# A transformer block with state-space, selected-attention, gating and per-layer-embedding branches

A Trainium2 kernel in Tile, and a series of changes to it. Each change is traced through the code, then its result is given.

The kernel streams its weights as 256 units; each unit is loaded by sync-queue DMA into a `raw` tile and split into a high part by ScalarE and a low part by VectorE, and TensorE then runs three matmuls per product. Results gather in PSUM tiles of the pools `pm`, `pa` and `psm`, and `defer` places most evacuations of the units' results zero to six steps after the last matmul. Longer side work (the first norm, the state-space part, attention) is written as generators that `pump` advances between units. Large buffers share the single-slot tags `S1` to `S7`, `XH`, `XL` and `kb`, and each slot passes on when the earlier tile's last access is done. Dependencies come from tile accesses; between steps 12 and 172 VectorE and ScalarE are also held to program order by `tc.manual_schedule`.

## The inputs

The reference program's inputs, by name, type and shape:

~~~text
x: float32 [1, 256, 2048]
p: float32 [1, 1, 256, 256]
g_mix: float32 [1, 2048]
w_in: float32 [1, 2048, 8272]
g_q: float32 [1, 512]
w_uq: float32 [1, 512, 1024]
w_uq_idx: float32 [1, 512, 1024]
g_kidx: float32 [1, 64]
a_re: float32 [1, 64, 64]
a_im: float32 [1, 64, 64]
log_dt: float32 [1, 64]
b_re: float32 [1, 64, 64, 16]
b_im: float32 [1, 64, 64, 16]
c_re: float32 [1, 64, 16, 64]
c_im: float32 [1, 64, 16, 64]
d_skip: float32 [1, 1024]
w_glu: float32 [1, 1024, 2048]
w_ssm_out: float32 [1, 1024, 2048]
w_attn_out: float32 [1, 1024, 2048]
w_o: float32 [1, 2048, 2048]
g_ple: float32 [1, 2048]
w_ple_gate: float32 [1, 2048, 2048]
w_ple: float32 [1, 256, 2048]
g_ple_post: float32 [1, 2048]
g_final: float32 [2048]
~~~

## The kernel

This version passes the check below. Parts that the changes do not touch are left out, as marked.

~~~python
import math
from contextlib import ExitStack
import concourse.bass as bass
import concourse.tile as tile
from concourse import mybir
from concourse.masks import make_identity
from concourse._compat import with_exitstack
F32 = mybir.dt.float32
F32R = mybir.dt.float32r
I32 = mybir.dt.int32
AF = mybir.ActivationFunctionType
ALU = mybir.AluOpType
AX = mybir.AxisListType
PSUM = bass.MemoryType.PSUM
DRAM = bass.MemoryType.DRAM
P = 128
T = 256
D = 2048
KT = 16
EPS = 1e-6
FILL = -3.0e38
MARK = -3.4028234663852886e38
NEG = -1.0e30
MAGIC = 12582912.0
VW = 336
GA1 = 3
NC = 4
CW = 512
OFF = 16
FIXED = (12, 172)
NWARM = 30
BUDGET = 1.3
TRLAG = 2
LASTU = 8
C_U, C_ZS, C_CQ, C_K, C_V, C_ZA, C_KI, C_GS, C_GA = 0, 1024, 2048, 2560, 2816, 3072, 4096, 4176, 6224
G_MIX, G_Q, G_PLE, G_DSK, G_KIDX = 0, 16, 20, 36, 44
N_GAIN = 45
@with_exitstack
def block_kernel(ctx: ExitStack, tc: tile.TileContext, A: dict, out: bass.AP):
    nc = tc.nc
    V, S, G, PE = nc.vector, nc.scalar, nc.gpsimd, nc.tensor
    TT, STT = nc.vector.tensor_tensor, nc.vector.scalar_tensor_tensor
    cp = ctx.enter_context(tc.tile_pool(name="cp", bufs=1))
    wp = ctx.enter_context(tc.tile_pool(name="wp", bufs=4))
    ev = ctx.enter_context(tc.tile_pool(name="ev", bufs=2))
    dp = ctx.enter_context(tc.tile_pool(name="dp", bufs=1, space=DRAM))
    pm = ctx.enter_context(tc.tile_pool(name="pm", bufs=3, space=PSUM))
    pa = ctx.enter_context(tc.tile_pool(name="pa", bufs=2, space=PSUM))
    psm = ctx.enter_context(tc.tile_pool(name="psm", bufs=1, space=PSUM))
    uid = [0]
    def nm(s):
        uid[0] += 1
        return f"{s}_{uid[0]}"
    def slot(tag, shape, dt=F32):
        return cp.tile(shape, dt, tag=tag, name=nm(tag))
    def const(s, shape, dt=F32):
        return cp.tile(shape, dt, tag=s, name=s)
    def etmp(tag, shape=(P, T), dt=F32, bufs=2):
        return ev.tile(list(shape), dt, tag=tag, name=nm(tag), bufs=bufs)
    def main_ps():
        return pm.tile([P, 512], F32, tag="main", name=nm("main"))
    def aux_ps():
        return pa.tile([P, 2, 512], F32, tag="aux", name=nm("aux"))
    def small_ps():
        return psm.tile([P, 512], F32, tag="small", name=nm("small"))
    NCH = A["wts"].shape[0]
    raws = {}
    dma_next = [0]
    chunks = []
    def issue_unit(between=None):
        n = dma_next[0]
        if n >= len(units):
            return
        c, h, cols = units[n][:3]
        kind, idx = chunks[c]
        r = wp.tile([P, 1024], F32, tag="raw", name=nm("raw"), bufs=5)
        src = (A["wts"][idx] if kind == "w" else A["wvk"][idx])[:, h * cols:(h + 1) * cols]
        q = 2 if between else 1
        for i in range(q):
            s = slice(i * cols // q, (i + 1) * cols // q)
            nc.sync.dma_start(r[:, s], src[:, s])
            if between and i == 0:
                between()
        raws[n] = r
        dma_next[0] += 1
    warm = cp.tile([P, T], mybir.dt.bfloat16, tag="rowA", name="warm")
    V.memset(warm, 0.0)
    wps = main_ps()
    gains = const("gains", [P, N_GAIN])
    xT = slot("S1", [P, KT, T])
    sabc = const("sabc", [P, 3, 32])
    def first_loads():
        def xload(q, k, n):
            q.dma_start(xT[:, k:k + n, :], A["xT"][:, k:k + n, :])
        nc.scalar.dma_start(gains, A["gains"])
        xload(nc.scalar, 0, 2)
        issue_unit(lambda: xload(nc.sync, 2, 2))
        xload(nc.sync, 4, 4)
        issue_unit()
        xload(nc.sync, 8, 4)
        xload(nc.sync, 12, 4)
        for i in range(3):
            issue_unit()
        nc.sync.dma_start(sabc, A["sabc"])
    def gcol(base, i, p0=0, p1=P):
        return gains[p0:p1, base + i:base + i + 1]
    ident = const("ident", [P, P])
    make_identity(nc, ident)
    ones = const("ones", [P, 2])
    V.memset(ones, 1.0)
    mhalf = const("mhalf", [P, 2])
    V.memset(mhalf, -0.5)
    first = const("first", [P, 2])
    def mm(o, l, r, start=True, stop=True, **kw):
        PE.matmul(o, l, r, start=start, stop=stop, **kw)
    def mm3(o, wh, wl, ah, al, start, stop):
        mm(o, wh, ah, start=start, stop=False)
        mm(o, wh, al, start=False, stop=False)
        mm(o, wl, ah, start=False, stop=stop)
    def transpose(o, i, idn):
        PE.matmul(o, i, idn, is_transpose=True)
    def rstd_cols(sq, n, denom, tag, more=None):
        v = (ev if tag == "rcq" else cp).tile([P, 2], F32, tag=tag + "_v", name=tag + "_v", bufs=1)
        if more is None:
            ps = small_ps()
            for t in range(2):
                mm(ps[:, 2 * t:2 * t + 2], sq[:n, t * P:(t + 1) * P], ones[:n, :])
            ss = ps[:, 0:4:2]
        else:
            ps = aux_ps()
            for m in (sq, more):
                for t in range(2):
                    mm(ps[:, t, 0:2], m[:n, t * P:(t + 1) * P], ones[:n, :], start=m is sq, stop=m is more)
            ss = ps[:, :, 0]
        V.tensor_scalar(v, ss, 1.0 / denom, EPS, ALU.mult, ALU.add)
        col = (ev if tag == "rcq" else cp).tile([P, 2], F32, tag=tag + "_c", name=tag + "_c", bufs=1)
        G.tensor_tensor(col, v, mhalf, ALU.pow)
        return col
    slots = {"row1": "rowA", "rowcq": "rowB"}
    def row_gen(sq, denom, tag, row):
        yield ("lag", 1)
        col = rstd_cols(sq, P, denom, tag)
        yield ("lag", 1)
        R[row] = row_of(col, row)
    def row_of(col, tag):
        ps = small_ps()
        for t in range(2):
            mm(ps[:, t * P:(t + 1) * P], col[:, t:t + 1].to_broadcast([P, P]), ident)
        row = cp.tile([P, T], F32, tag=slots[tag], name=tag)
        S.copy(row, ps[:, :T])
        return row
    units = []
    deferred = []
    step = [0]
    def defer(n, fn):
        deferred.append((step[0] + n, fn))
    def run_deferred(flush=False):
        while True:
            due = [d for d in deferred if flush or d[0] <= step[0]]
            if not due:
                return
            for d in due:
                deferred.remove(d)
            for d in due:
                d[1]()
    threads = []
    credit = [0.0]
    def spawn(gen, lag=0):
        t = [gen, step[0] + lag, False]
        threads.append(t)
        return t
    def spawn_first(gen):
        t = spawn(gen)
        threads.insert(0, threads.pop())
        return t
    def advance(t):
        try:
            r = next(t[0])
        except StopIteration:
            t[2] = True
            threads.remove(t)
            return 0.0
        if isinstance(r, tuple):
            t[1] = step[0] + r[1]
            return 0.0
        return r
    def pump(budget):
        credit[0] = min(credit[0] + budget, 3.0)
        while credit[0] > 0:
            ready = [t for t in threads if t[1] <= step[0]]
            if not ready:
                return
            credit[0] -= advance(ready[0])
    def drain(t):
        while not t[2]:
            advance(t)
    his, los = {}, {}
    R = {}
    def unit_tile(tag, u):
        j = u - (len(units) - LASTU)
        if 0 <= j < LASTU - 4:
            if j == 0:
                R[tag + "x"] = slot("S2" if tag == "hi" else "S3", [P, LASTU - 4, 1024], F32R)
            return R[tag + "x"][:, j, :]
        return wp.tile([P, 1024], F32R, tag=tag, name=nm(tag))
    def unit_hi(u):
        if u >= len(units):
            return
        cols = units[u][2]
        hi = unit_tile("hi", u)
        src = raws[u][:, :cols]
        q = 2 if u < 3 else 1
        for i in range(q):
            o = slice(i * cols // q, (i + 1) * cols // q)
            S.copy(hi[:, o], src[:, o])
        his[u] = hi
    def unit_lo(u):
        if u >= len(units):
            return
        cols = units[u][2]
        lo = unit_tile("lo", u)
        src = raws.pop(u)
        q = 2 if u < 3 else 1
        for i in range(q):
            o = slice(i * cols // q, (i + 1) * cols // q)
            TT(lo[:, o], src[:, o], his[u][:, o].bitcast(F32), ALU.subtract)
        los[u] = lo
    def add_chunk(u0, u1, cols=1024, idx=None):
        c = len(chunks)
        if idx is None:
            n = sum(1 for k in chunks if k[0] == "w")
            chunks.append(("w", n))
        else:
            chunks.append(("v", idx))
        units.append((c, 0, cols) + u0)
        units.append((c, 1, cols) + u1)
    def flush():
        run_deferred(True)
    def block_k16(act, evac, need=None, need1=None, M=P, acc=None, late=1, split=False):
        st = {}
        def go(h, hi, lo):
            ah, al = act()
            if h == 0:
                st["ps"] = (acc or main_ps)()
            ps = st["ps"]
            if split:
                for i, (w, a) in enumerate(((hi, ah), (lo, ah), (hi, al))):
                    for k in range(8):
                        kt = 8 * h + k
                        mm(ps[:M, :T], w[:, k * M:(k + 1) * M], a[:, kt, :], start=kt == 0 and i == 0,
                           stop=kt == 15 and i == 2)
            for k in range(0 if split else 8):
                kt = 8 * h + k
                mm3(ps[:M, :T], hi[:, k * M:(k + 1) * M], lo[:, k * M:(k + 1) * M], ah[:, kt, :], al[:, kt, :],
                    kt == 0, kt == 15)
            if h == 1:
                defer(late, lambda: evac(ps))
        return (lambda hi, lo: go(0, hi, lo), need), (lambda hi, lo: go(1, hi, lo), need1)
    def weave():
        units[-3], units[-2] = units[-2], units[-3]
    def block_tm(act, kts, evac, needs=None, aux=False):
        st = {}
        n = kts // 2
        def go(i, hi, lo):
            ah, al = act()
            if i == 0 and aux:
                ps = aux_ps()
                st["ps"] = [ps[:, 0, :], ps[:, 1, :]]
            elif i == 0:
                st["ps"] = [main_ps(), None]
            for h in range(2):
                if st["ps"][h] is None:
                    st["ps"][h] = main_ps()
                ps = st["ps"][h]
                hs = slice(h * P, (h + 1) * P)
                for k in range(2):
                    kt = 2 * i + k
                    w = slice(k * CW, (k + 1) * CW)
                    mm(ps, ah[:, kt, hs], hi[:, w], start=kt == 0, stop=False)
                    mm(ps, ah[:, kt, hs], lo[:, w], start=False, stop=False)
                    mm(ps, al[:, kt, hs], hi[:, w], start=False, stop=kt == kts - 1)
                if i == n - 1:
                    defer(h, lambda h=h, ps=ps: evac(h, ps))
        return [(lambda hi, lo, i=i: go(i, hi, lo), (needs or {}).get(i)) for i in range(n)]
    def add_tm(us):
        if len(us) == 1:
            us = us + [None]
        for a, b in zip(us[::2], us[1::2]):
            add_chunk(a, b)
    def block_small(act, kts, nblk, evacs, need=None):
        def go(hi, lo):
            ah, al = act()
            for b in range(nblk):
                ps = main_ps()
                for kt in range(kts):
                    o = (b * kts + kt) * P
                    mm3(ps[:, :T], hi[:, o:o + P], lo[:, o:o + P], ah[:, kt, :], al[:, kt, :], kt == 0, kt == kts - 1)
                defer(1, lambda ps=ps, e=evacs[b]: e(ps))
        return (go, need)
    def hilo(ap):
        return ap[:, 0], ap[:, 1]
    zs_d = dp.tile([8, P, T], F32, tag="zs_d", name="zs_d")
    za_d = dp.tile([8, P, T], F32, tag="za_d", name="za_d")
    gs_d = dp.tile([NC, 2, P, CW], F32, tag="gs_d", name="gs_d")
    ga_d = dp.tile([NC, 2, P, CW], F32, tag="ga_d", name="ga_d")
    def big_slot(tag, off=0):
        t = slot(tag, [P, KT * T + OFF], F32R)
        return t[:, off:off + KT * T].rearrange("p (k t) -> p k t", t=T)
    xgh = big_slot("XH")
    for t in ("sp_dt", "sp_mag", "sp_x"):
        const(t, [P, 32])
# ... lines 312 to 314 left out
    xsq = slot("S2", [P, KT, T])
    def xhi(ks):
        for k in ks:
            S.activation(xgh[:, k, :], xT[:, k, :], AF.Copy, scale=gcol(G_MIX, k))
    def xlo(ks):
        for k in ks:
            STT(xgl[:, k, :], xT[:, k, :], gcol(G_MIX, k), xgh[:, k, :].bitcast(F32), ALU.mult, ALU.subtract)
    def xnorm_gen():
        for h in range(2):
            S.activation(xsq[:, 8 * h:8 * h + 8, :], xT[:, 8 * h:8 * h + 8, :], AF.Square)
            yield 0.0
            yield ("lag", 1)
        for n in (8, 4, 2, 1):
            TT(xsq[:, 0:n, :], xsq[:, 0:n, :], xsq[:, n:2 * n, :], ALU.add)
            yield 1.0
        yield ("lag", 1)
        R["col1"] = rstd_cols(xsq[:, 0, :], P, D, "r1")
        yield ("lag", 1)
        R["row1"] = row_of(R["col1"], "row1")
    def xact():
        return xgh, xgl
    u = slot("S5", [P, 8, T])
    def ev_u(nb):
        def f(ps):
            drain(R["xnorm"])
            TT(u[:, nb, :].rearrange("p (r j m) -> p r j m", r=2, j=4),
               ps[:, :T].rearrange("p (m j r) -> p r j m", j=4, r=2),
               R["row1"].rearrange("p (m j r) -> p r j m", j=4, r=2), ALU.mult)
            if nb == 7:
                R["s5"] = spawn(s5_gen(), 1)
        return f
    ua = {}
    def first_acc(nb):
        def f():
            if nb == 0:
                ua["ps"] = aux_ps()
            return ua["ps"][:, nb, :]
        return f
    for nb in range(8):
        add_chunk(*block_k16(xact, ev_u(nb), acc=first_acc(nb) if nb < 2 else None,
                             late=(6, 5, 3, 2)[nb] if nb < 4 else 1, split=nb < 2))
        if nb == 1:
            weave()
    def ev_act(fn, dst, nb):
        def f(ps):
            t = etmp("t", bufs=9)
            TT(t, ps[:, :T], R["row1"], ALU.mult)
            def g():
                s = etmp("big", (P, CW), bufs=4)[:, :T]
                S.activation(s, t, fn)
                nc.scalar.dma_start(dst[nb], s)
            defer(1, g)
        return f
    def ev_gate(dst, nb):
        def f(h, ps):
            s = etmp("big", (P, CW), bufs=4)
            S.activation(s, ps, AF.Sigmoid, scale=R["col1"][:, h:h + 1])
            nc.scalar.dma_start(dst[nb, h], s)
        return f
    def ev_cq(nb):
        def f(ps):
            if nb == 0:
                R["cq"] = slot("S6", [P, 2, 4, T], F32R)
                R["cqacc"] = etmp("acc", bufs=1)
            t = etmp("t", bufs=9)
            TT(t, ps[:, :T], R["row1"], ALU.mult)
            hl = R["cq"]
            s = R["cqacc"] if nb == 0 else etmp("t", bufs=9)
            def a():
                S.activation(hl[:, 0, nb, :], t, AF.Copy, scale=gcol(G_Q, nb))
                S.activation(s, t, AF.Square)
            def g():
                STT(hl[:, 1, nb, :], t, gcol(G_Q, nb), hl[:, 0, nb, :].bitcast(F32), ALU.mult, ALU.subtract)
                if nb:
                    TT(R["cqacc"], R["cqacc"], s, ALU.add)
                if nb == 3:
                    R["cqt"] = spawn_first(row_gen(R["cqacc"], 512, "rcq", "rowcq"))
            defer(1, a)
            defer(2, g)
        return f
    ki = const("ki", [P, T])
    wtok = const("wtok", [P, 2, 16])
    def ev_k(nb):
        def f(ps):
            if nb == 0:
                R["kv"] = slot("kb", [P, 2, 2, T])
            TT(R["kv"][:, 0, nb, :], ps[:, :T], R["row1"], ALU.mult)
        return f
    vst = {}
    def ki_gen():
# ... lines 405 to 409 left out
        V.tensor_scalar(var, ssq, 1.0 / 64, EPS, ALU.mult, ALU.add)
        G.tensor_tensor(rk, var, mhalf, ALU.pow)
        V.tensor_scalar(wtok, kis[:, :, 64:80], 0.03125, None, ALU.mult)
        yield ("lag", 1)
# ... lines 414 to 419 left out
        for t in range(2):
            transpose(ps[:, t * P:(t + 1) * P], kin[:, t, :], ident)
        S.activation(ki, ps[:, :T], AF.Copy, scale=gcol(G_KIDX, 0))
    def vunit(i):
        def go(hi, lo):
            if i == 0:
                vst["ps"] = [main_ps(), main_ps()]
            for k in range(2):
                kt = 2 * i + k
                w = slice(k * VW, (k + 1) * VW)
                for t in range(2):
                    ps = vst["ps"][t][:, :VW]
                    ts_ = slice(t * P, (t + 1) * P)
                    mm(ps, xgh[:, kt, ts_], hi[:, w], start=kt == 0, stop=False)
                    mm(ps, xgh[:, kt, ts_], lo[:, w], start=False, stop=False)
                    mm(ps, xgl[:, kt, ts_], hi[:, w], start=False, stop=kt == 15)
            if i == 7:
                def e():
                    vst["kis"] = etmp("kis", (P, 2, 80), bufs=1)
                    vst["kin"] = etmp("kin", (P, 2, P), bufs=1)
                    for n in ("ssq", "var", "rk"):
                        vst[n] = etmp("k" + n, (P, 2), bufs=1)
                    for t in range(2):
                        c1 = R["col1"][:, t:t + 1]
                        V.tensor_scalar(vst["kis"][:, t, :], vst["ps"][t][:, 256:VW], c1, None, ALU.mult)
                        S.activation(R["kv"][:, 1, t, :], vst["ps"][t][:, :256], AF.Copy, scale=c1)
                    R["kit"] = spawn_first(ki_gen())
                defer(1, e)
        return (go, None)
    def ev_q(i):
        def f(ps):
            if i == 0:
                drain(R["cqt"])
                R["qq"] = slot("S2", [P, 16, T])
            TT(R["qq"][:, i, :], ps[:, :T], R["rowcq"], ALU.mult)
            if i == 15:
                R["attn"] = spawn(attn_gen(), 1)
        return f
    def ev_glu(nb):
        st = {}
        def fb(ps):
            st["b"] = etmp("t", bufs=9)
            S.activation(st["b"], ps[:, :T], AF.Sigmoid)
            st["z"] = etmp("zld", bufs=2)
            nc.sync.dma_start(st["z"], zs_d[nb])
        def fa(ps):
            if nb == 0:
                R["ys"] = slot("S3", [P, 2, 8, T], F32R)
            hl = R["ys"]
            t = etmp("t", bufs=9)
            TT(t, ps[:, :T], st["b"], ALU.mult)
            y = etmp("t", bufs=9)
            TT(y, t, st["z"], ALU.mult)
            defer(1, lambda: S.copy(hl[:, 0, nb, :], y))
            defer(2, lambda: TT(hl[:, 1, nb, :], y, hl[:, 0, nb, :].bitcast(F32), ALU.subtract))
        return [fb, fa]
    def ccol(nb):
        return slice(nb * CW, (nb + 1) * CW)
    def gate_load(src, nb):
        for h in range(2):
            g = etmp("big", (P, CW), bufs=4)
            nc.sync.dma_start(g, src[nb, h])
            R.setdefault("gld", {})[nb, h] = g
    def ring():
        R["ring"] = slot("S4", [P, 4, CW])
        R["ri"] = 0
    def tmp():
        R["ri"] += 1
        return R["ring"][:, R["ri"] % 4, :]
    def ev_sso(nb):
        def f(h, ps):
            if nb == 0 and h == 0:
                R["os"] = slot("S1", [P, 2, D])
            g = R["gld"].pop((nb, h))
            TT(R["os"][:, h, ccol(nb)], ps, g, ALU.mult)
        return f
    def to_channels(src, nb, done):
        ps = aux_ps()
        for h in range(2):
            for b in range(4):
                o = (b % 2) * T + h * P
                transpose(ps[:, b // 2, o:o + P], src[:, h, nb * CW + b * P:nb * CW + (b + 1) * P], ident)
        done(ps.rearrange("p a (b t) -> p (a b) t", b=2))
    def ev_ao(nb):
        def tr(ps):
            r = slice(4 * nb, 4 * nb + 4)
            S.copy(R["mh"][:, r, :], ps)
            TT(R["ml"][:, r, :], ps, R["mh"][:, r, :].bitcast(F32), ALU.subtract)
        def f(h, ps):
            if nb == 0 and h == 0:
                R["mh"] = slot("S2", [P, KT, T], F32R)
                R["ml"] = slot("S3", [P, KT, T], F32R)
                ring()
            g = R["gld"].pop((nb, h))
            t = tmp()
            TT(t, ps, g, ALU.mult)
            o = R["os"][:, h, ccol(nb)]
            TT(o, t, o, ALU.add)
            if h == 1:
                defer(TRLAG, lambda: to_channels(R["os"], nb, tr))
        return f
    def ev_o(nb):
        def tr(ps):
            for b in range(4):
                k = 4 * nb + b
                S.activation(R["x2h"][:, k, :], ps[:, b, :], AF.Copy, scale=gcol(G_PLE, k))
            for b in range(4):
                k = 4 * nb + b
                STT(R["x2l"][:, k, :], ps[:, b, :], gcol(G_PLE, k), R["x2h"][:, k, :].bitcast(F32),
                    ALU.mult, ALU.subtract)
        def f(h, ps):
            if nb == 0 and h == 0:
                R["x2"] = slot("S1", [P, 2, D])
                R["x2h"] = big_slot("XH", OFF)
                R["x2l"] = big_slot("XL", OFF)
                R["sq2"] = const("sq2", [P, 2, NC])
            x2 = R["x2"][:, h, ccol(nb)]
            TT(x2, ps, R["gld"].pop((nb, h)), ALU.add)
            S.activation(tmp(), x2, AF.Square, accum_out=R["sq2"][:, h, nb:nb + 1])
            if h == 1:
                defer(TRLAG, lambda: to_channels(R["x2"], nb, tr))
                if nb == NC - 1:
                    defer(1, lambda: R.__setitem__("r2", rstd_tok(R["sq2"], D, "r2")))
        return f
    def rstd_tok(sq, denom, tag):
        tile = (lambda n: etmp(n, (P, 2), bufs=1)) if tag == "r2" else (lambda n: const(n, [P, 2]))
        v = tile(tag + "_v")
        V.tensor_reduce(v, sq, AX.X, ALU.add)
        V.tensor_scalar(v, v, 1.0 / denom, EPS, ALU.mult, ALU.add)
        c = tile(tag + "_c")
        G.tensor_tensor(c, v, mhalf, ALU.pow)
        return c
    def pg_part(ps, h, c, j, late=0, final=False):
        x2 = R["x2"][:, h, c]
        n = c.stop - c.start
        s = tmp()[:, :n]
        S.activation(s, ps[:, :n], AF.Sigmoid, scale=R["r2"][:, h:h + 1])
        def g():
            TT(s, s, R["e"][:, h, c], ALU.mult)
            TT(x2, x2, s, ALU.add)
            S.activation(s, x2, AF.Square, accum_out=R["sq3"][:, h, j:j + 1])
            if not final:
                TT(x2, x2, R["gfin"][:, c], ALU.mult)
        defer(late, g)
    def ev_pg(nb):
        def f(h, ps):
            if nb == 0 and h == 0:
                R["sq3"] = const("sq3", [P, 2, NC + 1])
                V.memset(R["sq3"], 0.0)
            pg_part(ps, h, ccol(nb), nb, 0 if nb == NC - 1 else 1)
        return f
    last = []
    def last_half0():
        ev = ev_pg(NC - 1)
        def go(i, hi, lo):
            last.append((hi, lo))
            if i == 0:
                R["ps0"] = main_ps()
            last_mm(R["ps0"], 0, i, slice(0, CW))
            if i == LASTU - 1:
                defer(0, lambda: ev(0, R["ps0"]))
        return [(lambda hi, lo, i=i: go(i, hi, lo), None) for i in range(LASTU)]
    def last_mm(ps, h, i, c):
        hi, lo = last[i]
        ah, al = R["x2h"], R["x2l"]
        n = c.stop - c.start
        hs = slice(h * P, (h + 1) * P)
        for k in range(2):
            kt = 2 * i + k
            w = slice(k * CW + c.start, k * CW + c.stop)
            mm(ps[:, :n], ah[:, kt, hs], hi[:, w], start=kt == 0, stop=False)
            mm(ps[:, :n], ah[:, kt, hs], lo[:, w], start=False, stop=False)
            mm(ps[:, :n], al[:, kt, hs], hi[:, w], start=False, stop=kt == KT - 1)
    def half_sum(h):
        v = etmp(f"r3v{h}", (P, 2), bufs=1)
        V.tensor_reduce(v[:, 0:1], R["sq3"][:, h, :NC], AX.X, ALU.add)
        V.tensor_scalar(v[:, 0:1], v[:, 0:1], 1.0 / D, EPS, ALU.mult, ALU.add)
        return v
    def finish_half(h):
        v = half_sum(h) if h == 0 else R["s3"]
        if h:
            V.tensor_scalar(v[:, 0:1], R["sq3"][:, h, NC:NC + 1], 1.0 / D, v[:, 0:1], ALU.mult, ALU.add)
        G.tensor_tensor(v[:, 1:2], v[:, 0:1], mhalf[:, 0:1], ALU.pow)
        for q in range(4):
            o = R["x2"][:, h, ccol(q)]
            if q == 0:
                S.activation(o, o, AF.Copy, scale=v[:, 1:2])
            elif h and q == 3:
                V.tensor_scalar(o[:, :T], o[:, :T], v[:, 1:2], None, ALU.mult)
                STT(o[:, T:], o[:, T:], v[:, 1:2], R["gfin"][:, 3 * CW + T:], ALU.mult, ALU.mult)
            else:
                V.tensor_scalar(o, o, v[:, 1:2], None, ALU.mult)
            (nc.scalar if h and q % 3 == 0 else nc.sync).dma_start(out[h, :, ccol(q)], o)
    sm = {}
    def st_(name, shape=(P, 32), dt=F32):
        t = cp.tile(list(shape), dt, tag="sp_" + name, name="sp_" + name)
        sm[name] = t
        return t
# ... lines 618 to 632 left out
    NPOW = 7
# ... lines 634 to 636 left out
        def tt(o, a, b, op):
            V.tensor_tensor(o, a, b, op)
# ... lines 639 to 685 left out
        def cmul(i, xr, xi, yr, yi):
            t0, t1 = st_("er"), st_("eq")
            tt = TT
            tt(t0, xi, yi, ALU.mult)
            tt(t1, xr, yr, ALU.mult)
            tt(pre[:, i], t1, t0, ALU.subtract)
            tt(t0, xr, yi, ALU.mult)
            tt(t1, xi, yr, ALU.mult)
            tt(psi[:, i, 1], t1, t0, ALU.add)
            V.tensor_scalar(psi[:, i, 0], psi[:, i, 1], -1.0, None, ALU.mult)
# ... lines 696 to 700 left out
    def bc(ap, n):
        return ap.unsqueeze(-1).to_broadcast(list(ap.shape) + [n])
    def s5_tables():
        yield from s5_small()
        ab, f = R["abar"], R["f"]
        for t in ("sqe", "sq2"):
            const(t, [P, 2, NC])
        const("sq3", [P, 2, NC + 1])
        slot("S4", [P, 8, T])
        slot("S6", [P, 8, T])
        big_slot("S7")
        slot("S3", [P, KT, T])
        bp = slot("S4", [P, 2, 32, 32])
        nc.sync.dma_start(bp, A["sb"])
        ct = slot("S3", [P, 2, 2, 32, 32])
        nc.sync.dma_start(ct[:, 0, 0], A["sc"][:, 0])
        ci = slot("S7", [P, 2, 32, 32])
        nc.sync.dma_start(ci[:, 0], A["sc"][:, 1])
        yield 0.0
        bb = slot("S1", [P, 2, 32, 2, 32])
        def cmul_v(o, xr, xi, yr, yi, op):
            TT(o, xr, bc(yr, 32), ALU.mult)
            yield 1.14
            TT(ci[:, 1], xi, bc(yi, 32), ALU.mult)
            yield 1.14
            TT(o, o, ci[:, 1], op)
            yield 1.14
        br, bi = bp[:, 0], bp[:, 1]
        Br, Bi = bb[:, 0, :, 1, :], bb[:, 1, :, 1, :]
        abr, abi, nabi = ab[:, 0], ab[:, 1], ab[:, 2]
        yield from cmul_v(Br, br, bi, f[:, 0], f[:, 1], ALU.subtract)
        yield from cmul_v(Bi, bi, br, f[:, 0], f[:, 1], ALU.add)
        yield from cmul_v(bb[:, 0, :, 0, :], Br, Bi, abr, abi, ALU.subtract)
        yield from cmul_v(bb[:, 1, :, 0, :], Bi, Br, abr, abi, ALU.add)
        S.activation(ct[:, 1, 0], ci[:, 0], AF.Copy, scale=-1.0)
        R["ct"] = ct
        R["s5b"] = spawn_first(s5_states(bb))
        yield from cmul_v(ct[:, 0, 1], ct[:, 0, 0], ci[:, 0], abr, abi, ALU.subtract)
        yield from cmul_v(ct[:, 1, 1], ct[:, 0, 0], ct[:, 1, 0], nabi, abr, ALU.add)
        yield from s5_powers()
    def s5_states(bb):
# ... lines 742 to 774 left out
        for hf in range(2):
            E = slot("S1" if hf else "S7", [P, 2, 16, P])
# ... lines 777 to 791 left out
    def s5_gen():
# ... lines 793 to 799 left out
        W = slot("S4", [P, 2, 2, 16, 32])
        for hf in range(2):
            while "E" not in R or len(R["E"]) <= hf:
                yield ("lag", 1)
            E = R["E"][hf]
# ... lines 805 to 822 left out
            Z = E5[:, :, :, 3, :].rearrange("p c t (a b) -> p c t a b", b=4)
# ... lines 824 to 872 left out
    def attn_gen():
# ... lines 874 to 880 left out
        for qt in (1, 0):
# ... lines 882 to 884 left out
            for g in range(4):
# ... lines 886 to 893 left out
                for i in range(2):
                    for par in range(2):
# ... lines 896 to 900 left out
                        yield 0.4
            G.affine_select(out=score, in_=score, pattern=[[-1, n]], compare_op=ALU.is_ge, fill=FILL,
                            base=qt * P, channel_multiplier=1)
            yield ("lag", 1)
            for r in range(8):
# ... lines 906 to 908 left out
                yield 0.85
            G.affine_select(out=score, in_=score, pattern=[[-1, n]], compare_op=ALU.is_ge, fill=FILL,
                            base=qt * P, channel_multiplier=1)
            yield ("lag", 1)
            V.tensor_scalar(score, score, MARK, NEG, ALU.not_equal, ALU.mult)
            yield 0.3
            L = L1 if qt else L0
            mx = etmp(f"mx{qt}", (P, 8), bufs=1)
            sums = etmp(f"sums{qt}", (P, 8), bufs=1)
            for g in range(2):
                ps = aux_ps()
                for i in range(4):
                    mm(ps[:, i // 2, (i % 2) * n:(i % 2 + 1) * n], qq[:, 4 * g + i, qs], kT[:, g, :n])
                yield ("lag", 1)
                for i in range(2):
                    h = 4 * g + 2 * i
                    STT(L[:, h:h + 2, :], ps[:, i, :2 * n].rearrange("p (a s) -> p a s", a=2), 128 ** -0.5,
                        score.unsqueeze(1).to_broadcast([P, 2, n]), ALU.mult, ALU.add)
                    yield 0.65
# ... lines 928 to 939 left out
        def fin(h, ps):
            z = zts.pop(h)
            y = etmp("t", bufs=9)
            TT(y, ps, z, ALU.mult)
            yield 0.4
            yield ("lag", 1)
            S.copy(ya[:, 0, h, :], y)
            yield 0.0
            yield ("lag", 1)
            TT(ya[:, 1, h, :], y, ya[:, 0, h, :].bitcast(F32), ALU.subtract)
            yield 0.4
        zts = {}
        for h in range(8):
            ps = aux_ps()
            transpose(ps[:, 0, 0:P], L0[:, h, :], ident)
            transpose(ps[:, 0, P:2 * P], L1[:, h, 0:P], ident)
# ... lines 956 to 958 left out
            zts[h] = etmp("zld", bufs=2)
            nc.sync.dma_start(zts[h], za_d[h])
            yield 0.0
            yield ("lag", 1)
            kv = slice((h // 4) * P, (h // 4) * P + P)
            o = ps[:, 1, :T]
            mm(o, vv[:, 0, kv], pt[:, :T], start=True, stop=False, skip_group_check=True)
            mm(o[:, P:T], vv[:, 1, kv], pt[:, T:], start=False, stop=True, skip_group_check=True)
            yield ("lag", 1)
            yield from fin(h, o)
    def e_gen():
        e = R["e"]
        yield ("lag", 1)
        re = rstd_tok(R["sqe"], D, "re")
        yield ("lag", 1)
        for nb in range(NC):
            for h in range(2):
                o = e[:, h, ccol(nb)]
                STT(o, o, re[:, h:h + 1], R["gpost"][:, ccol(nb)], ALU.mult, ALU.mult)
                yield 0.7
    def ev_e(nb):
        def f(h, ps):
            if nb == 0 and h == 0:
                R["sqe"] = const("sqe", [P, 2, NC])
            V.tensor_copy(R["e"][:, h, ccol(nb)], ps)
            S.activation(tmp(), ps, AF.Square, accum_out=R["sqe"][:, h, nb:nb + 1])
            if nb == NC - 1 and h == 1:
                R["gpost"] = slot("S6", [P, D])
                nc.sync.dma_start(R["gpost"], A["grow"][0:1, :].to_broadcast([P, D]))
                R["gfin"] = slot("S5", [P, D])
                nc.sync.dma_start(R["gfin"], A["grow"][1:2, :].to_broadcast([P, D]))
                R["et"] = spawn(e_gen())
        return f
    for nb in range(8):
        add_chunk(*block_k16(xact, ev_act(AF.Silu, zs_d, nb)))
    for nb in range(NC):
        add_tm(block_tm(xact, KT, ev_gate(gs_d, nb)))
    for nb in range(8):
        add_chunk(*block_k16(xact, ev_act(AF.Silu, za_d, nb)))
    for nb in range(GA1):
        add_tm(block_tm(xact, KT, ev_gate(ga_d, nb)))
    for nb in range(4):
        add_chunk(*block_k16(xact, ev_cq(nb), need=["s5b"] if nb == 0 else None))
    for nb in range(2):
        add_chunk(*block_k16(xact, ev_k(nb)))
    for c in range(4):
        add_chunk(vunit(2 * c), vunit(2 * c + 1), cols=2 * VW, idx=c)
    for c in range(4):
        add_chunk(*[block_small(lambda: hilo(R["cq"]), 4, 2, [ev_q(4 * c + 2 * h), ev_q(4 * c + 2 * h + 1)])
                    for h in range(2)])
    for nb in range(8):
        eb, ea = ev_glu(nb)
        add_chunk(block_small(lambda: hilo(R["yg"]), 8, 1, [eb], need=["s5"] if nb == 0 else None), block_small(lambda: hilo(R["yg"]), 8, 1, [ea]))
    def pre_gate(src, nb):
        return lambda: gate_load(src, nb)
    for nb in range(GA1, NC):
        add_tm(block_tm(xact, KT, ev_gate(ga_d, nb)))
    for nb in range(NC):
        add_tm(block_tm(lambda: hilo(R["ys"]), 8, ev_sso(nb), {0: [pre_gate(gs_d, nb)]}))
    def split_p():
        ph = slot("S5", [P, 2, 2, T], F32R)
        S.copy(ph[:, 0], R["pT"])
        TT(ph[:, 1], R["pT"], ph[:, 0].bitcast(F32), ALU.subtract)
        R["ph"] = ph
    def load_p():
        R["pT"] = slot("S6", [P, 2, T])
        nc.sync.dma_start(R["pT"], A["pT"])
    for nb in range(NC):
        needs = {0: [pre_gate(ga_d, nb)]}
# ... lines 1028 to 1031 left out
        if nb == 3:
            needs[0].append(split_p)
        add_tm(block_tm(lambda: hilo(R["ya"]), 8, ev_ao(nb), needs))
    def start_e():
        R["e"] = slot("S7", [P, 2, D])
    for nb in range(0, NC, 2):
        es = [block_tm(lambda: hilo(R["ph"]), 2, ev_e(nb + i), {0: [start_e]} if nb + i == 0 else None, aux=True)
              for i in range(2)]
        add_chunk(es[0][0], es[1][0])
    for nb in range(NC):
        add_tm(block_tm(lambda: (R["mh"], R["ml"]), KT, ev_o(nb), {4: [pre_gate(A["xtok"], nb)]}))
        if nb == 0:
            units.insert(-5, units.pop(-9))
    for nb in range(NC - 1):
        add_tm(block_tm(lambda: (R["x2h"], R["x2l"]), KT, ev_pg(nb), {7: ["et"]} if nb == 0 else None))
    add_tm(last_half0())
    assert sum(1 for c in chunks if c[0] == "w") == NCH, (len(chunks), NCH)
    R["xnorm"] = spawn(xnorm_gen(), 2)
    R["s5t"] = spawn(s5_tables(), 7)
    first_loads()
    S.activation(first, mhalf, AF.Copy)
    for i in range(NWARM):
        mm(wps[:, :T], warm[:, :P], warm)
    unit_hi(0)
    xhi(range(8))
    unit_lo(0)
    xlo(range(8))
    unit_hi(1)
    unit_lo(1)
    unit_hi(2)
    xhi(range(8, 16))
    xlo(range(8, 16))
    for i in range(2):
        issue_unit()
    NU = len(units)
    order = None
    for s in range(NU):
        step[0] = s
        if s == FIXED[0]:
            order = ExitStack()
            order.enter_context(tc.manual_schedule(engines={mybir.EngineType.DVE, mybir.EngineType.Activation}))
        if s == FIXED[1]:
            order.close()
        fn, need = units[s][3:]
        for n in need or ():
            if callable(n):
                n()
            else:
                run_deferred()
                drain(R[n])
        fn(his.pop(s), los.pop(s))
        unit_hi(s + 3)
        run_deferred()
        unit_lo(s + 2)
        issue_unit()
        pump(BUDGET)
    flush()
    parts = [slice(0, CW // 2), slice(CW // 2, CW)]
    pss = []
    for j, c in enumerate(parts):
        pss.append(main_ps())
        for i in range(LASTU):
            last_mm(pss[j], 1, i, c)
        if j == 0:
            finish_half(0)
    base = (NC - 1) * CW
    for j, c in enumerate(parts):
        pg_part(pss[j], 1, slice(base + c.start, base + c.stop), NC - 1 + j, final=j == 1)
        flush()
        if j == 0:
            R["s3"] = half_sum(1)
    finish_half(1)
def _prepare(i):
# ... lines 1105 to 1108 left out
    def k16(m):
        n = m.shape[1] // 128
        return m.reshape(16, 128, n, 128).transpose(2, 1, 0, 3).reshape(n, 128, 2048)
    def k8(m):
        n = m.shape[1] // 256
        return m.reshape(8, 128, n, 2, 128).transpose(2, 1, 3, 0, 4).reshape(n, 128, 2048)
    def k4(m):
        n = m.shape[1] // 512
        return m.reshape(4, 128, n, 4, 128).transpose(2, 1, 3, 0, 4).reshape(n, 128, 2048)
    def tm(m):
        g, n = m.shape[0] // 512, m.shape[1] // 512
        return m.reshape(g, 4, 128, n, 512).transpose(3, 0, 2, 1, 4).reshape(n * g, 128, 2048)
    def tm2(m):
        n = m.shape[1] // 1024
        return m.reshape(2, 128, n, 2, 512).transpose(2, 1, 3, 0, 4).reshape(n, 128, 2048)
# ... lines 1124 to 1144 left out
    wvk = wvk.reshape(4, 4, 128, VW).transpose(0, 2, 1, 3).reshape(4, 128, 4 * VW)
    def cols(v):
        return v.reshape(-1, 128).T
    gk = np.zeros((128, 1), np.float32)
    gk[:64, 0] = i["g_kidx"][0]
    gk[64:, 0] = i["g_kidx"][0]
    gains = np.concatenate([cols(i["g_mix"][0]), cols(i["g_q"][0]), cols(i["g_ple"][0]),
                            cols(i["d_skip"][0]), gk], axis=1)
    grow = np.stack([i["g_ple_post"][0], i["g_final"]])
    xtok = i["x"][0].reshape(2, 128, 4, 512).transpose(2, 0, 1, 3)
    xT = i["x"][0].T.reshape(16, 128, 256)
    def gn(a):
        return a.reshape(32, 2, 64).transpose(1, 2, 0).reshape(128, 32)
    ldt = np.broadcast_to(i["log_dt"][0].reshape(64, 1), (64, 64))
    sabc = np.stack([gn(i["a_re"][0]), gn(i["a_im"][0]), gn(ldt)], axis=1)
    def pad(a):
        o = np.zeros((2, 64, 32, 2, 16), np.float32)
        a = a.reshape(32, 2, 64, 16)
        for g in range(2):
            o[g, :, :, g, :] = a[:, g].transpose(1, 0, 2)
        return o.reshape(128, 32, 32)
    sb = np.stack([pad(i["b_re"][0]), pad(i["b_im"][0])], axis=1)
    sc = np.stack([pad(i["c_re"][0].transpose(0, 2, 1)), pad(i["c_im"][0].transpose(0, 2, 1))], axis=1)
    return {
        "wts": f(wts), "wvk": f(wvk), "xT": f(xT.transpose(1, 0, 2)), "xtok": f(xtok), "grow": f(grow),
        "pT": f(i["p"][0, 0].T.reshape(2, 128, 256).transpose(1, 0, 2)),
        "gains": f(gains), "sabc": f(sabc), "sb": f(sb), "sc": f(sc),
    }
def kernel(**inputs):
    import numpy as _np
    import concourse.bacc as _bacc
    import concourse.tile as _tile
    from concourse import mybir as _mybir
    from concourse.bass_utils import run_bass_kernel_spmd as _run
    nc = _bacc.Bacc("TRN2", target_bir_lowering=False, num_devices=1)
    arrays, args = {}, {}
    for name, a in _prepare(inputs).items():
        arrays[f"in_{name}_dram"] = a
        args[name] = nc.dram_tensor(f"in_{name}_dram", a.shape, _mybir.dt.from_np(a.dtype), kind="ExternalInput").ap()
    o = nc.dram_tensor("out_0_dram", (2, 128, 2048), F32, kind="ExternalOutput").ap()
# ... lines 1185 to 1190 left out
~~~

## The check

Each version is built for the chip and then run in the instruction-level simulator with its race detector on. The run must end, and the outputs must be finite and agree with the reference within bounds. A version can fail by a data race (a PSUM bank conflict among them), a semaphore race, a deadlock, NaN or inf, wrong values, a read of memory that it has not written, or a refusal by the build. The simulator fills memory that was never written with NaN and refuses most reads of bytes that still belong to an earlier tile. Tile gives a tile its slot at its first write; tiles of one tag take their slots in the order in which the code first writes them, while other ready work may be reordered; a deadlock over slots is found when the kernel is built.

## Change 1, to the kernel above

~~~diff
--- before.py
+++ after.py
@@ -27,7 +27,6 @@
 NC = 4
 CW = 512
 OFF = 16
-FIXED = (12, 172)
 NWARM = 30
 BUDGET = 1.3
 TRLAG = 2
@@ -35,11 +34,17 @@
 C_U, C_ZS, C_CQ, C_K, C_V, C_ZA, C_KI, C_GS, C_GA = 0, 1024, 2048, 2560, 2816, 3072, 4096, 4176, 6224
 G_MIX, G_Q, G_PLE, G_DSK, G_KIDX = 0, 16, 20, 36, 44
 N_GAIN = 45
+class InOrder:
+    def __init__(self, tc, engine):
+        self.tc, self.engine = tc, engine
+    def __getattr__(self, name):
+        f = getattr(self.engine, name)
+        return lambda *a, **k: self.tc.keep_in_program_order(f(*a, **k))
 @with_exitstack
 def block_kernel(ctx: ExitStack, tc: tile.TileContext, A: dict, out: bass.AP):
     nc = tc.nc
-    V, S, G, PE = nc.vector, nc.scalar, nc.gpsimd, nc.tensor
-    TT, STT = nc.vector.tensor_tensor, nc.vector.scalar_tensor_tensor
+    V, S, G, PE = InOrder(tc, nc.vector), InOrder(tc, nc.scalar), nc.gpsimd, nc.tensor
+    TT, STT = V.tensor_tensor, V.scalar_tensor_tensor
     cp = ctx.enter_context(tc.tile_pool(name="cp", bufs=1))
     wp = ctx.enter_context(tc.tile_pool(name="wp", bufs=4))
     ev = ctx.enter_context(tc.tile_pool(name="ev", bufs=2))
@@ -1064,14 +1069,8 @@
     for i in range(2):
         issue_unit()
     NU = len(units)
-    order = None
     for s in range(NU):
         step[0] = s
-        if s == FIXED[0]:
-            order = ExitStack()
-            order.enter_context(tc.manual_schedule(engines={mybir.EngineType.DVE, mybir.EngineType.Activation}))
-        if s == FIXED[1]:
-            order.close()
         fn, need = units[s][3:]
         for n in need or ():
             if callable(n):
~~~

This change removes the `FIXED` window and sends every call through `V`, `S`, `TT` and `STT` to `tc.keep_in_program_order`, from the first step to the last. Two things are to be checked: whether each in-order first write to a reused slot follows all VectorE and ScalarE readers of the earlier tile, and whether `InOrder` passes on every call and result the kernel uses.

`pa` gives the tag `aux` two slots. The units of `ev_e(0)`, `ev_e(1)` and `ev_e(2)` run at steps 188, 189 and 190, and `units.insert(-5, units.pop(-9))` puts `ev_e(3)` at step 194. The second half of `ev_ao(3)` is evacuated at step 188 and queues `to_channels(R["os"], nb, tr)` for step 190. `run_deferred` keeps list order, so there `tr` comes before the second half of `ev_e(1)`, queued at step 189.

By then the tiles of `ev_e(1)` and `ev_e(2)` hold both `aux` slots, and the transposes need a third. `S.copy(R["mh"][:, r, :], ps)` waits for those transposes. Behind it in ScalarE's kept order stands the `AF.Square` read that would release `ev_e(1)`'s tile; `V.tensor_copy` stands likewise behind the `TT` into `R["ml"]`. The circle is closed. The later `aux` tile of `ev_e(3)` is never written, so its matmuls never read `ph`, and `R["gfin"]` cannot get the one `S5` slot.

`InOrder` itself forwards `*a` and `**k` to the engine's method, and the printed calls discard the returned value.

Verdict: it deadlocks.

Result: the version deadlocked.

~~~text
DeadlockException: Deadlock detected!
Tile S5_943_6404 (needed by I-6405, InstDMACopy from kernel.py::994) is waiting for a slot of tag 'S5' of pool 'cp' (bufs=1); all of that tag's slots are held by S5_896_6133.
Tile big_1007_6769 (needed by I-6770, InstDMACopy from kernel.py::486) is waiting for a slot of tag 'big' of pool 'ev' (bufs=4); all of that tag's slots are held by big_946_6410, big_947_6412, big_978_6598, big_979_6600.
Tile raw_925_6305 (needed by I-6306, InstDMACopy from kernel.py::86) is waiting for a slot of tag 'raw' of pool 'wp' (bufs=5); all of that tag's slots are held by raw_904_6174, raw_908_6203, raw_911_6223, raw_916_6248, raw_920_6271.
[cut]
~~~

## Change 2, to the kernel above

~~~diff
--- before.py
+++ after.py
@@ -27,7 +27,6 @@
 NC = 4
 CW = 512
 OFF = 16
-FIXED = (12, 172)
 NWARM = 30
 BUDGET = 1.3
 TRLAG = 2
@@ -1064,14 +1063,8 @@
     for i in range(2):
         issue_unit()
     NU = len(units)
-    order = None
     for s in range(NU):
         step[0] = s
-        if s == FIXED[0]:
-            order = ExitStack()
-            order.enter_context(tc.manual_schedule(engines={mybir.EngineType.DVE, mybir.EngineType.Activation}))
-        if s == FIXED[1]:
-            order.close()
         fn, need = units[s][3:]
         for n in need or ():
             if callable(n):
~~~

This change removes `FIXED` and the `tc.manual_schedule` window, so VectorE and ScalarE work is ordered by the scheduler throughout. Two things are to be checked: whether reused slots such as `S1` to `S7` and `kb` can always be released under any order the scheduler may choose, and whether every dependency between steps 12 and 172 is carried by tile accesses rather than by the window.

`cp` has `bufs=1`, so a first write such as the `TT` into `R["os"]` waits until every access of the earlier `S1` tile is done. Without the window a waiting `TT` holds back no other VectorE work; ready readers pass it. Under one tag the code fixes which tile takes the next slot, so running a ready instruction never takes a slot from another waiting tile: it takes at most the slot its own tile is next for, and otherwise it only helps to release slots. Completion therefore does not depend on the order chosen. The window only added order edges over 160 of 256 steps. The kernel above completes with those edges, so the smaller set also lets every order complete.

The window named `EngineType.DVE` and `EngineType.Activation` alone; TensorE, GpSimd and the sync queue never took order from it. `R["row1"]` is written by `S.copy(row, ps[:, :T])` and read by `TT` in `ev_u`, which is emitted after `drain(R["xnorm"])`. `R["cqacc"]` is summed in place. `zs_d`, `za_d`, `gs_d` and `ga_d` are tiles of `dp`, so each store and its later load are accesses of one tile. Those accesses carry the order.

Verdict: it passes the check.

Result: the version passed the check.

## Change 3, to the kernel above

~~~diff
--- before.py
+++ after.py
@@ -27,7 +27,7 @@
 NC = 4
 CW = 512
 OFF = 16
-FIXED = (12, 172)
+FIXED = (20, 250)
 NWARM = 30
 BUDGET = 1.3
 TRLAG = 2
~~~

This change moves the window of fixed VectorE and ScalarE order from steps 12 to 172 to steps 20 to 250. Two things are to be checked: whether every slot first written between steps 172 and 250 is released by instructions that precede that write in each fixed engine's order, and whether the work of steps 12 to 19, now free to move, leaves slots the window can take.

Step 172 is the first `ev_ao` unit, so the new window also covers all of `ev_ao`, `ev_e` and `ev_o`. `ev_ao(3)` ends at step 187; its second half is evacuated at step 188 and queues `to_channels` with `TRLAG = 2`, for step 190. The `ev_e` units at steps 188, 189 and 190 each open an `aux` tile, and `pa` has two slots. At step 190 `run_deferred` emits `to_channels` and `tr` first, then the second half of `ev_e(1)`, then the first half of `ev_e(2)`.

When `ev_e(0)`'s tile is released, `ev_e(2)` takes its slot, so two slots are held. The transposes need one. The reads that would free `ev_e(1)`'s tile follow `S.copy(R["mh"][:, r, :], ps)` on ScalarE and the `TT` into `R["ml"]` on VectorE, and both of those wait for the transposes. Nothing in this circle can move. `ev_e(3)` at step 194 gets no `aux` tile, its matmuls do not finish with `ph`, and `R["gfin"]` waits for `S5`.

Steps 12 to 19 precede the window, and no tile of this circle comes from them.

Verdict: it deadlocks.

Result: the version deadlocked.

~~~text
DeadlockException: Deadlock detected!
Tile S5_943_6406 (needed by I-6407, InstDMACopy from kernel.py::989) is waiting for a slot of tag 'S5' of pool 'cp' (bufs=1); all of that tag's slots are held by S5_896_6135.
Tile big_1007_6771 (needed by I-6772, InstDMACopy from kernel.py::481) is waiting for a slot of tag 'big' of pool 'ev' (bufs=4); all of that tag's slots are held by big_946_6412, big_947_6414, big_978_6600, big_979_6602.
Tile raw_925_6307 (needed by I-6308, InstDMACopy from kernel.py::81) is waiting for a slot of tag 'raw' of pool 'wp' (bufs=5); all of that tag's slots are held by raw_904_6176, raw_908_6205, raw_911_6225, raw_916_6250, raw_920_6273.
[cut]
~~~

## Change 4, on top of change 2

This one passes the check and is taken as given; later changes start from it.

~~~diff
--- before.py
+++ after.py
@@ -34,6 +34,12 @@
 C_U, C_ZS, C_CQ, C_K, C_V, C_ZA, C_KI, C_GS, C_GA = 0, 1024, 2048, 2560, 2816, 3072, 4096, 4176, 6224
 G_MIX, G_Q, G_PLE, G_DSK, G_KIDX = 0, 16, 20, 36, 44
 N_GAIN = 45
+class InOrder:
+    def __init__(self, tc, engine):
+        self.tc, self.engine = tc, engine
+    def __getattr__(self, name):
+        f = getattr(self.engine, name)
+        return lambda *a, **k: self.tc.keep_in_program_order(f(*a, **k))
 @with_exitstack
 def block_kernel(ctx: ExitStack, tc: tile.TileContext, A: dict, out: bass.AP):
     nc = tc.nc
~~~

## Change 5, on top of change 4

~~~diff
--- before.py
+++ after.py
@@ -27,6 +27,7 @@
 NC = 4
 CW = 512
 OFF = 16
+FIXED = (40, 132)
 NWARM = 30
 BUDGET = 1.3
 TRLAG = 2
@@ -43,8 +44,8 @@
 @with_exitstack
 def block_kernel(ctx: ExitStack, tc: tile.TileContext, A: dict, out: bass.AP):
     nc = tc.nc
-    V, S, G, PE = nc.vector, nc.scalar, nc.gpsimd, nc.tensor
-    TT, STT = nc.vector.tensor_tensor, nc.vector.scalar_tensor_tensor
+    V, S, G, PE = InOrder(tc, nc.vector), InOrder(tc, nc.scalar), nc.gpsimd, nc.tensor
+    TT, STT = V.tensor_tensor, V.scalar_tensor_tensor
     cp = ctx.enter_context(tc.tile_pool(name="cp", bufs=1))
     wp = ctx.enter_context(tc.tile_pool(name="wp", bufs=4))
     ev = ctx.enter_context(tc.tile_pool(name="ev", bufs=2))
~~~

This change defines `FIXED = (40, 132)` and makes `V`, `S`, `TT` and `STT` go through `InOrder`, so their instructions keep program order. Two things are to be checked: whether each first write to a reused slot comes after all VectorE and ScalarE readers of the earlier tile over the whole kernel, and whether the extent of the ordering, given where `FIXED` is read, suits every step.

Each `ev_e` unit opens one `aux` tile with a half per token block; the halves are evacuated zero and one step later. `ev_e(1)` runs at step 189, so its second half falls at step 190, where `ev_e(2)` opens its own tile. `pa` has `bufs=2`, and these two tiles fill it. Also due at step 190, and queued earlier, at step 188, is `to_channels(R["os"], nb, tr)` of `ev_ao(3)`, whose transposes need a third `aux` tile.

In kept order ScalarE meets `S.copy(R["mh"][:, r, :], ps)` before the `AF.Square` read of `ev_e(1)`'s tile, and VectorE meets the `TT` into `R["ml"]` before `V.tensor_copy`. The copy waits for the transposes, the transposes for a slot, and the slot for reads behind the copy. `ev_e(3)`, later under the same tag, never finishes reading `ph`, so the load of `R["gfin"]` waits on `S5`.

`FIXED = (40, 132)` is read by no line: the version it starts from has no window. The order set by `InOrder` spans all 256 steps, steps 188 to 190 among them, so the build ends in a deadlock.

Verdict: it deadlocks.

Result: the version deadlocked.

~~~text
DeadlockException: Deadlock detected!
Tile S5_943_6404 (needed by I-6405, InstDMACopy from kernel.py::995) is waiting for a slot of tag 'S5' of pool 'cp' (bufs=1); all of that tag's slots are held by S5_896_6133.
Tile big_1007_6769 (needed by I-6770, InstDMACopy from kernel.py::487) is waiting for a slot of tag 'big' of pool 'ev' (bufs=4); all of that tag's slots are held by big_946_6410, big_947_6412, big_978_6598, big_979_6600.
Tile raw_925_6305 (needed by I-6306, InstDMACopy from kernel.py::87) is waiting for a slot of tag 'raw' of pool 'wp' (bufs=5); all of that tag's slots are held by raw_904_6174, raw_908_6203, raw_911_6223, raw_916_6248, raw_920_6271.
[cut]
~~~
